# A change to a kernel

A Trainium2 kernel in raw Bass. Each change is traced through the code before it is run; then its result is given, and at the end why.

## The inputs

From the reference program:

~~~python
D_MODEL = 1024
BATCH = 1
SEQ = 128
DEPTH = 2
DEC_BATCH = 1
DEC_SEQ = 256
PAST_LEN = 128
GRID_W = 64
N_MIXERS = 2
N_LAYERS_A = (DEPTH + 1) // 2
N_LAYERS_B = DEPTH // 2
HD_A = 64
H_A = D_MODEL // (2 * HD_A)
H_B = 16
HD_B = D_MODEL // H_B
NA_KH = 8
NA_KW = 16
ROPE_BASE = 10000.0
N_GROUPS = 4
EXP_PER_GROUP = 8
N_EXPERTS = N_GROUPS * EXP_PER_GROUP
TOP_K = 2
D_EXPERT = 512
MOE_BLOCK = 128
Q_BLOCK = 128
LN_EPS = 1e-5
DEEPNORM_ALPHA = (2.0 * DEPTH) ** 0.25
DEEPNORM_BETA = (8.0 * DEPTH) ** -0.25
kernel_name = 'hybrid_diffattn_natten_hmoe_prefix_step'
_drawn_inputs = setup_inputs
def setup_inputs(seed: int = 0) -> dict:
    key = jax.random.key(seed)
    ks = jax.random.split(key, 26)
    f32 = jnp.float32
    D = D_MODEL
    def nrm(k, shape, scale):
        return jax.random.normal(k, shape, f32) * scale
    return {
        'x_prompt': nrm(ks[0], (BATCH, SEQ, D), 1.0),
        'x_sample': nrm(ks[1], (DEC_BATCH, DEC_SEQ, D), 1.0),
        'cache_a_k': nrm(ks[2], (DEC_BATCH, N_LAYERS_A, PAST_LEN, 2 * H_A, HD_A), 1.0),
        'cache_a_v': nrm(ks[3], (DEC_BATCH, N_LAYERS_A, PAST_LEN, H_A, 2 * HD_A), 1.0),
        'cache_b_k': nrm(ks[4], (DEC_BATCH, N_LAYERS_B, PAST_LEN, H_B, HD_B), 1.0),
        'cache_b_v': nrm(ks[5], (DEC_BATCH, N_LAYERS_B, PAST_LEN, H_B, HD_B), 1.0),
        'c': nrm(ks[6], (DEC_BATCH, D), 1.0),
        'c_ctx': nrm(ks[7], (D,), 1.0),
        'w_ada': nrm(ks[8], (DEPTH, D, 6 * D), 0.5 * D ** -0.5),
        'b_ada': nrm(ks[9], (DEPTH, 6 * D), 0.02),
        'ln_g': 1.0 + nrm(ks[10], (DEPTH, 2, D), 0.02),
        'ln_b': nrm(ks[11], (DEPTH, 2, D), 0.02),
        'w_qkv_a': nrm(ks[12], (N_LAYERS_A, D, 3 * D), D ** -0.5),
        'lam_a': nrm(ks[13], (N_LAYERS_A, 4, HD_A), 0.1),
        'subln_a': 1.0 + nrm(ks[14], (N_LAYERS_A, 2 * HD_A), 0.02),
        'w_o_a': nrm(ks[15], (N_LAYERS_A, D, D), DEEPNORM_BETA * D ** -0.5),
        'w_qkv_b': nrm(ks[16], (N_LAYERS_B, D, 3 * D), D ** -0.5),
        'rpb_b': nrm(ks[17], (N_LAYERS_B, H_B, 2 * NA_KH - 1, 2 * NA_KW - 1), 0.02),
        'w_o_b': nrm(ks[18], (N_LAYERS_B, D, D), DEEPNORM_BETA * D ** -0.5),
        'w_rg': nrm(ks[19], (DEPTH, D, N_GROUPS), D ** -0.5),
        'b_rg': nrm(ks[20], (DEPTH, N_GROUPS), 0.01),
        'w_re': nrm(ks[21], (DEPTH, D, N_EXPERTS), D ** -0.5),
        'b_re': nrm(ks[22], (DEPTH, N_EXPERTS), 0.01),
        'w_gate': nrm(ks[23], (DEPTH, N_EXPERTS, D, D_EXPERT), D ** -0.5),
        'w_up': nrm(ks[24], (DEPTH, N_EXPERTS, D, D_EXPERT), D ** -0.5),
        'w_down': nrm(ks[25], (DEPTH, N_EXPERTS, D_EXPERT, D), DEEPNORM_BETA * D_EXPERT ** -0.5),
    }
def setup_inputs(seed=0):
    import zlib
    import numpy as np
    out = dict(_drawn_inputs(seed))
    spreads = {}
    factors = {'cache_b_k': 6.238,
     'cache_b_v': 5.197,
     'lam_a': 8.0,
     'subln_a': 31.501,
     'rpb_b': 200.0,
     'b_rg': 54.463,
     'b_re': 64.0}
    for name, (base, spread) in spreads.items():
        noise = np.random.default_rng([zlib.crc32(name.encode()), seed]).standard_normal(out[name].shape)
        drawn = base * np.exp(spread * noise) if base else spread * noise
        out[name] = jnp.asarray(drawn.astype(out[name].dtype))
    for name, factor in factors.items():
        out[name] = (out[name] * factor).astype(out[name].dtype)
    return out
~~~

## The kernel

This version passes the check below. Parts that the changes do not touch are left out, as marked.

~~~python
from contextlib import ExitStack
import math
import numpy as np
import concourse.bass as bass
from concourse import mybir
P = 128
D = 1024
KD = D // P
NT = 3
LAYERS = 2
HEADS = 16
HD = 64
PAIRS = HEADS // 2
NE = 32
NG = 4
EPG = NE // NG
DE = 512
TOPK = 2
BUFS = 3
G = 4
BLK = P // G
FW = DE // G
W = 2 * FW
# ... lines 24 to 29 stand in the diff
POOL_CHUNKS = (3, 5)
CH = 2048
GRID_W = 64
NA_KH, NA_KW = 8, 16
ROWS = 256 // GRID_W
BM = 6
BREP = 8
SCALE = HD ** -0.5
ALPHA = (2.0 * LAYERS) ** 0.25
# ... lines 39 to 44 left out
I32 = mybir.dt.int32
# ... lines 46 to 48 left out
NTHR = NT * P // BLK
N_CUM = NE + BUFS
C_ID, C_POS, C_TRI, C_ONE, C_IOTA, C_TOK, C_ROPE, C_WIN, C_BASE, C_LOW, C_THR, C_SPARE, C_SKIP, C_PIECE, C_SEL, C_ZERO = np.cumsum(
    [0, P, P, P, P, P, NT, 2 * 2 * 32, GRID_W, N_CUM, NE, NTHR, 1, 1, 1, P]).tolist()
C_N = C_ZERO + P
T_LIST, T_CUM = 0, NE
T_NBLK = T_CUM + N_CUM
T_TRIP, T_NLD, T_NALL, T_PRE, T_BASE = (T_NBLK + i for i in (1, 2, 3, 4, 6))
T_N = T_BASE + N_CUM
def constants():
# ... lines 59 to 61 left out
    c[:, C_POS:C_POS + P] = p[None, :] % BLK
# ... lines 63 to 77 left out
    c[:, C_THR:C_THR + NTHR] = BLK * np.arange(NTHR)[None, :]
    c[:, C_BASE:C_BASE + N_CUM] = np.array(BASE)[np.arange(N_CUM) % BUFS][None, :]
    c[:, C_LOW:C_LOW + NE] = np.arange(NE)[None, :] - 1000.0
    c[:, C_SPARE] = TOPK * NT * P + 1 + p % BLK
    c[:, C_SKIP] = 2.0 * NT * P * (p % BLK)
    c[:, C_PIECE] = p // BLK
    for j in range(G):
        c[j, C_SEL + j * BLK:C_SEL + j * BLK + 2] = 1.0
    return c
def backbone_kernel(nc, x_prompt, x_sample, cache_a_k, cache_a_v, cache_b_k, cache_b_v, c, c_ctx,
# ... lines 88 to 91 left out
    with ctx:
        def sb(name, shape, dt=F32):
            return ctx.enter_context(nc.sbuf_tensor(name, shape, dt))
        def overlay(tensors):
            with ExitStack() as s:
                return [s.enter_context(nc.sbuf_tensor(n, shape, dt)) for n, shape, dt in tensors]
        def sem(name):
            return ctx.enter_context(nc.semaphore(name))
        def sem2(name):
            return [sem(f"{name}_{l}") for l in range(LAYERS)]
        cst = sb("cst", [P, C_ZERO])
        x = sb("x", [P, NT, D])
        modb = sb("modb", [P, 4, D])
        wr = sb("wr", [P, LAYERS, KD, NG + NE])
        br = sb("br", [P, LAYERS, NG + NE])
        condr = sb("condr", [P, 2, KD])
        cond = sb("cond", [P, KD, BLK])
        modT = sb("modT", [P, 2, 2, KD])
        lnc = sb("lnc", [P, 2, KD])
        nmr = sb("nmr", [P, NT])
        lamb = sb("lamb", [P, 4 * HD])
        lam = sb("lam", [P, 4])
        negm = sb("negm", [P, 2, 2])
        sums = sb("sums", [P, 2, 2, PAIRS])
        sqs = sb("sqs", [P, 2, 4])
        hvar = sb("hvar", [P, 4])
        hrs = sb("hrs", [P, 2, 4])
        htmp = sb("htmp", [P, 4])
        hpol = sb("hpol", [P, 4])
        subc = sb("subc", [P, KD])
        rsum = sb("rsum", [P, 2 * HEADS])
        st = sb("st", [P, 2, 6])
        mv = sb("mv", [P, NT, 2])
        var = sb("var", [P, 8])
        newt = sb("newt", [P, 8])
# ... lines 127 to 134 stand in the diff
        (ring,) = overlay([("ring", [P, BUFS * RING, CH], F32)])
        raw = ring[:, 0:RING, :]
        sb("raw_region", [P, RING * CH])
        qkv, hT, qT, kT, kctx, vctx, o = overlay([
            ("qkv", [P, NT, 3 * D], F32), ("hT", [P, KD, NT * P], F32), ("qT", [P, KD, NT * P], F32),
            ("kT", [P, KD, 4 * P], F32), ("kctx", [P, D], F32), ("vctx", [P, D], F32), ("o", [P, NT, D], F32)])
# ... lines 141 to 151 stand in the diff
        probT = [hTf[:, 768 * (2 + i):768 * (3 + i)].rearrange("p (h n) -> p h n", h=2) for i in range(2)]
        oT = qT
        lnb = kT[:, :, :].rearrange("p k n -> p (k n)").rearrange("p (v d) -> p v d", v=4)
        rt = kT[:, :, :].rearrange("p k n -> p (k n)")
        ypair = qkv[:, :, :].rearrange("p t n -> p (t n)").rearrange("p (s d) -> p s d", d=D)
        ysum = ypair[:, 2 * NT:3 * NT, :]
        ps_t = ctx.enter_context(nc.psum_tensor("ps", [P, 8 * 512], F32))
        ps = ps_t[:, :].rearrange("p (b n) -> p b n", b=8)
        def tile_ps(t):
            return ps_t[:, 1024 * t:1024 * (t + 1)]
        ident = cst[:, C_ID:C_ID + P]
        ones = cst[:, C_ONE:C_ONE + P]
# ... lines 164 to 170 stand in the diff
        st_land = [sem(f"st_land{i}") for i in range(RING)]
        st_free = sem("st_free")
        cond_rdy = sem("cond_rdy")
        mt_ps, mt_rdy, hp_act, hp_dve = sem("mt_ps"), sem("mt_rdy"), sem("hp_act"), sem("hp_dve")
        mbias_ld = sem("mbias_ld")
        mblk_saved = [sem(f"mblk_saved{i}") for i in range(2)]
        mblk_ev = sem("mblk_ev")
        mod_ld, mod_used, lnb_ld = sem("mod_ld"), sem("mod_used"), sem("lnb_ld")
        lam_rdy = sem("lam_rdy")
        pad_done, x2_done = sem("pad_done"), sem("x2_done")
        bias_ld, bias_rdy = sem("bias_ld"), sem("bias_rdy")
        ld_cond = sem("ld_cond")
        out_done = sem("out_done")
        ctx_ld = sem2("ctx_ld")
        h_rdy, hT_ps, hT_rdy = sem2("h_rdy"), sem2("hT_ps"), sem2("hT_rdy")
        qkv_done, qkv_ev = sem2("qkv_done"), sem2("qkv_ev")
        wo_done = sem2("wo_done")
        roped = sem("roped")
        qk_ps, qT_ev, kT_ev = sem2("qk_ps"), sem2("qT_ev"), sem2("kT_ev")
        sc_done, negm_rdy, exp_done, comb_done = sem2("sc_done"), sem2("negm_rdy"), sem2("exp_done"), sem2("comb_done")
        pT_done, pT_ev, pv_done, o_ev, o_rdy = sem2("pT_done"), sem2("pT_ev"), sem2("pv_done"), sem2("o_ev"), sem2("o_rdy")
        oT_ps, oT_rdy = sem2("oT_ps"), sem2("oT_rdy")
        xm_rdy, xmod_w, xT_ps, xT_rdy = sem2("xm_rdy"), sem2("xmod_w"), sem2("xT_ps"), sem2("xT_rdy")
        rt_pe, rt_dve, rt_act = sem2("rt_pe"), sem2("rt_dve"), sem2("rt_act")
        tab_rdy, tok_rdy, rt_free = sem2("tab_rdy"), sem2("tok_rdy"), sem2("rt_free")
# ... lines 196 to 202 stand in the diff
        sq_done, sq_rdy, hn_rdy = sem("sq_done"), sem("sq_rdy"), sem("hn_rdy")
        yg_ld = [[sem(f"yg_ld{l}_{t}") for t in range(NT)] for l in range(LAYERS)]
        x_rdy, y_half, nmr_rdy = sem2("x_rdy"), sem2("y_half"), sem("nmr_rdy")
        h_last, y_out = sem("h_last"), sem("y_out")
        QKV_A = KD
        WO0 = [QKV_A + 12 + 4 * KD]
        ADA1 = WO0[0] + WO_N
        QKV_B = ADA1 + KD
# ... lines 211 to 232 left out
        def wait_chunk(eng, n):
            eng.wait_ge(st_land[n % RING], 16 * (n // RING + 1))
        def table(eng, col, lo, hi):
            return eng.value_load(tabi[0:1, bass.ds(col, 1)] if not isinstance(col, int) else tabi[0:1, col:col + 1],
                                  min_val=lo, max_val=hi)
        def wait_apart(eng, step, s, value):
            eng.wait_ge(s, value)
            eng.sem_inc(step, 1)
# ... lines 241 to 246 left out
        def _(sp):
            def load_ada(i, k):
                n = ada_chunk(i, k)
                lo = (i % 3) * CH
                sp.wait_ge(st_free, n + 1)
                if k == 0:
                    sp.dma_start(mbias[:, i % 2, :], b_ada[i // 3, lo:lo + CH].rearrange("(j n) -> j n", j=G))\
                        .then_inc(mbias_ld, 16)
                sp.dma_start(raw[:, n % RING, :], w_ada[i // 3].rearrange("(p k) n -> p k n", k=KD)[:, k, lo:lo + CH])\
                    .then_inc(st_land[n % RING], 16)
            for k in range(KD):
                load_ada(0, k)
            for l in range(LAYERS):
                wq = w_qkv[l].rearrange("a (k p) n -> p (a k) n", k=KD)
                for cidx in range(12):
                    n = qkv_chunk(l, cidx)
                    g, ck = cidx // 4, cidx % 4
                    sp.wait_ge(st_free, n + 1)
                    if l and cidx < RING:
                        wait_apart(sp, sp_steps, *taken(0, n % RING, n_all))
                    sp.dma_start(raw[:, n % RING, :].rearrange("p (k n) -> p k n", k=2),
                                 wq[:, 2 * ck:2 * ck + 2, g * D:(g + 1) * D]).then_inc(st_land[n % RING], 16)
                    if l == 0:
                        for i, k in waves_of(cidx):
                            load_ada(i, k)
                wo = w_o[l].rearrange("a (k p) n -> p (a k) n" if l else "a (p k) n -> p (a k) n", k=KD)
                for c in range(WO_N):
                    n = WO0[l] + c
                    sp.wait_ge(st_free, n + 1)
# ... lines 276 to 281 stand in the diff
                    landed = i * 16
                    for s in range(RING):
                        if freed is None:
                            last = MOE0[l] - 1 - (MOE0[l] - 1 - s) % RING if i == 1 else MOE0[l] - 1 - (KD if l == 0 else 0)
                            sp.wait_ge(st_free, RING + last + 1)
                            if i:
                                sp.wait_ge(moe_land[l][s], landed)
                        else:
                            wait_apart(sp, sp_steps, *taken(l, s, freed))
                            sp.wait_ge(moe_land[l][s], landed)
                        dst = ring[:, base + s:base + s + 1, :] if isinstance(base, int) else ring[:, bass.ds(base + s, 1), :]
                        if s < GU:
                            src = (w_gate, w_up)[s % 2][l, bass.ds(e, 1)]
                            src = src.rearrange("a (p k) n -> p (a k) n", k=KD)[:, 4 * (s // 2):4 * (s // 2) + 4, :]
                            dst = dst.rearrange("p a (k n) -> p (a k) n", k=4)
                        else:
                            src = w_down[l, bass.ds(e, 1)]
                            src = src.rearrange("a (c m p) n -> p (a c) m n", c=2, m=2)[:, s - GU, :, :]
                            dst = dst.rearrange("p a (m n) -> p (a m) n", m=2)
                        sp.dma_start(dst, src).then_inc(moe_land[l][s], 16)
                sp.wait_ge(sel_rdy[l], 1)
                picks = [table(sp, T_PRE + i, 0, NE - 1) for i in range(2)]
                sp.wait_ge(out_done, 32 * (l + 1))
                for i in range(2):
# ... lines 306 to 312 stand in the diff
                load(2, table(sp, T_LIST + 2, 0, NE - 1), BASE[2], None)
                with sp.Fori(BUFS, n_load) as i:
                    load(i, table(sp, T_LIST + i, 0, NE - 1), table(sp, T_BASE + i, 0, 2 * RING),
                         table(sp, T_CUM - 1 + i, 0, NB))
                landed = n_load * 16
                for s in range(RING):
# ... lines 319 to 329 stand in the diff
                sp.dma_start(dst, x[:, t, :]).then_inc(y_out, 16)
# ... lines 331 to 336 stand in the diff
            pool.wait_ge(pad_done, 32)
            for hf in range(2):
                for r in range(BREP):
                    pool.dma_start(bpad[hf].rearrange("(h m) r n -> h m r n", m=BM)[:, :, r, 48:48 + 2 * NA_KW - 1],
                                   rpb_b[0, :, 5 - hf:5 - hf + BM, :]).then_inc(pad_done, 16)
            def rows(l, cnd, vec):
                return mdram[l, cnd:cnd + 1, vec * D:(vec + 1) * D].to_broadcast([P, D])
            def load_mod(l, stage):
# ... lines 345 to 347 left out
            def load_gates(l, stage):
                dst = modb if stage else lnb
                for cnd in range(2):
                    pool.dma_start(dst[:, cnd, :], rows(l, cnd, 3 * stage + 2)).then_inc(lnb_ld, 16)
            def load_affine(l, stage):
                dst = modb if stage else lnb
                for i, w in enumerate((ln_g, ln_b)):
                    pool.dma_start(dst[:, 2 + i, :], w[l, stage:stage + 1, :].to_broadcast([P, D])).then_inc(lnb_ld, 16)
            def chain(ins):
                pool.drain()
                return ins
            for l in range(LAYERS):
                ck, cv = ((cache_a_k, cache_a_v), (cache_b_k, cache_b_v))[l]
                if l == 0:
                    pool.wait_ge(st_free, RING + KD)
                pool.dma_start(kctx[:, :], ck[0, 0].rearrange("t h d -> t (h d)")).then_inc(ctx_ld[l], 16)
                pool.dma_start(vctx[:, :], cv[0, 0].rearrange("t h d -> t (h d)")).then_inc(ctx_ld[l], 16)
                if l == 1:
# ... lines 366 to 369 left out
                    for hf in range(2):
                        for qh in range(BREP):
                            src = bass.AP(tensor=bpad.tensor, offset=hf * HEADS * BM * BREP * P + 63 - 8 * qh,
# ... lines 373 to 377 left out
                pool.dma_start(nk[0, 0].rearrange("t h d -> t (h d)"), qkv[:, 0, D:2 * D]).then_inc(out_done, 16)
                pool.wait_ge(qkv_ev[l], 9)
                pool.dma_start(nv[0, 0].rearrange("t h d -> t (h d)"), qkv[:, 0, 2 * D:3 * D]).then_inc(out_done, 16)
# ... lines 381 to 384 left out
                def head_norm(q):
                    t, half = q // 2, q % 2
                    s0, ss, r = sums[:, t % 2, 0, 4 * half:4 * half + 4], sqs[:, half, :], hrs[:, half, :]
# ... lines 388 to 394 left out
                    ri = r.bitcast(I32)
                    chain(pool.tensor_scalar(ri, hvar[:, :].bitcast(I32), -0.5, float(0x5F3759DF), ALU.mult, ALU.add))
# ... lines 397 to 424 left out
                pool.wait_ge(out_done, 32 * (l + 1))
                pool.wait_ge(tok_rdy[l], 1)
                def gather(b):
                    later = not isinstance(b, int)
                    pool.tensor_copy(idx[:, :], toki[:, bass.ds(b, 1)] if later else toki[:, b:b + 1])\
                        .then_inc(idx_rdy[l], 1)
                    wait_apart(pool, pool_steps, idx_rdy[l], b + 1)
                    pool.indirect_dma_start(out=xg[:, :], out_offset=None, in_=xmod.rearrange("r (j w) -> (r j) w", j=G),
# ... lines 433 to 447 stand in the diff
                gather(0)
                pool.wait_ge(tab_rdy[l], 1)
# ... lines 450 to 463 stand in the diff
        @block.scalar
        def _(act):
            small = 0
            def load(dst, src):
                nonlocal small
                act.dma_start(dst, src).then_inc(ld_small, 16)
                small += 16
            act.dma_start(condr[:, 0, :], c_ctx.rearrange("(p k) -> p k", k=KD)).then_inc(ld_cond, 16)
            act.dma_start(condr[:, 1, :], c[0].rearrange("(p k) -> p k", k=KD)).then_inc(ld_cond, 16)
            act.dma_start(cst[:, :], consts[:, 0:C_ZERO]).then_inc(ld_x, 16)
# ... lines 474 to 478 left out
            load(lamb[:, :], lam_a.rearrange("a f d -> a (f d)").to_broadcast([P, 4 * HD]))
            for r in range(P // 16):
                load(subc[16 * r:16 * (r + 1), :], subln_a[0].rearrange("(b k) -> b k", k=KD))
            def take_ada(i):
                act.wait_ge(st_free, RING + ada_chunk(i, KD - 1) + 1)
# ... lines 484 to 487 left out
                act.activation(mst[:, i % 2, :], ps[:, ADA_BANK[i], :], ACT.Copy).then_inc(mblk_ev, 1)
                if i:
                    act.wait_ge(mblk_ev, i + 1)
                    lo = (i % 3) * CH
                    for c in range(2):
                        act.dma_start(mdram[i // 3, c, lo:lo + CH].rearrange("(j n) -> j n", j=G), mst[c:P:BLK, i % 2, :])\
                            .then_inc(mblk_saved[i % 2], 16)
                if i == 3:
                    for r, w in enumerate((ln_g, ln_b)):
                        act.dma_start(mst[2 + r:2 * BLK:BLK, 1, :], w[0, 1].rearrange("(j n) -> j n", j=2)).then_inc(lnc_ld, 16)
# ... lines 498 to 506 left out
            def load_wr(dst, src):
                act.dma_start(dst, src).then_inc(ld_wr, 16)
            for l in range(LAYERS):
                for w, lo, hi in ((w_rg, 0, NG), (w_re, NG, NG + NE)):
                    rows = w[l].rearrange("(j r h b) n -> b r j h n", j=G, h=2, b=G)
                    for b in range(G):
                        for j in range(G):
                            load_wr(wr[b * BLK:(b + 1) * BLK, l, 2 * j:2 * j + 2, lo:hi], rows[b, :, j])
                load_wr(br[:, l, 0:NG], b_rg[l:l + 1, :].to_broadcast([P, NG]))
                load_wr(br[:, l, NG:], b_re[l:l + 1, :].to_broadcast([P, NE]))
            act.wait_ge(lam_rdy, 1)
            act.activation(lam[:, 2:4], lam[:, 0:2], ACT.Exp).then_inc(lam_rdy, 1)
            def take_transposed(dst, done, ready, tiles=range(NT)):
                for t in tiles:
                    act.wait_ge(done, t + 1)
                    act.activation(dst[:, :, t * P:(t + 1) * P], tile_ps(t).rearrange("p (k n) -> p k n", k=KD),
                                   ACT.Copy).then_inc(ready, 1)
            for l in range(LAYERS):
# ... lines 525 to 529 left out
                for g in range(3):
                    for t in range(NT):
                        if t < NT - 1:
                            act.wait_ge(qkv_done[l], 2 * g + t + 1)
                        else:
                            act.wait_ge(st_free, RING + qkv_chunk(l, 4 * g + 3) + 1)
                        act.activation(qkv[:, t, g * D:(g + 1) * D], tile_ps(t), ACT.Copy).then_inc(qkv_ev[l], 1)
# ... lines 537 to 579 left out
                for h in range(2):
                    act.wait_ge(xT_ps[l], NT + h)
                    act.activation(qT[:, 4 * h:4 * h + 4, 2 * P:3 * P], ps[:, 4 + h, :].rearrange("p (k n) -> p k n", k=4),
                                   ACT.Copy).then_inc(xT_rdy[l], 1)
                rx = rt[:, 64:64 + 15]
                act.wait_ge(rt_dve[l], 2)
                act.activation(rx, rx, ACT.Exp).then_inc(rt_act[l], 1)
                if l == 0:
# ... lines 588 to 606 stand in the diff
                    for t in range(2):
                        act.activation(x[:, t, :], x[:, t, :], ACT.Identity, bias=nmr[:, t:t + 1], scale=rstd[:, t:t + 1])\
                            .then_inc(h_rdy[1], 1)
        @block.tensor
        def _(pe):
            mm = nc.tensor.matmul
            pe.sem_inc(st_free, RING)
            for l in range(LAYERS):
# ... lines 615 to 617 left out
            def ada_wave(i, k):
                if k == 2:
                    pe.wait_ge(mbias_ld, 16 * (i + 1))
                if k == KD - 1:
                    for j in range(G):
                        mm(ps[j * BLK:(j + 1) * BLK, ADA_BANK[i], :], cst[0:G, C_SEL + j * BLK:C_SEL + (j + 1) * BLK],
                           mbias[:, i % 2, :], start=False, stop=False)
                n = ada_chunk(i, k)
                wait_chunk(pe, n)
                for j in range(G):
                    ins = mm(ps[j * BLK:(j + 1) * BLK, ADA_BANK[i], :], cond[:, k, :],
                             raw[:, n % RING, j * 512:(j + 1) * 512], start=(k == 0), stop=(k == KD - 1))
# ... lines 630 to 640 left out
            def project(lhs, nk, k0, slot, last, tile_done):
                for kk in range(nk):
                    k = k0 + kk
                    for t in range(NT):
                        for hf in range(2):
                            ins = mm(ps[:, 2 * t + hf, :], lhs[:, k, t * P:(t + 1) * P],
                                     raw[:, slot, kk * D + hf * 512:kk * D + (hf + 1) * 512],
# ... lines 648 to 658 left out
            def turn_mod(i, bank):
                for kk in range(4):
                    ins = nc.tensor.transpose(ps[:, bank, kk * P:(kk + 1) * P], mst[:, i, kk * P:(kk + 1) * P], ident)
# ... lines 662 to 664 left out
            for l in range(LAYERS):
# ... lines 666 to 675 left out
                for g in range(3):
                    if g:
                        pe.wait_ge(qkv_ev[l], 3 * g)
                    for ck in range(4):
                        n = qkv_chunk(l, 4 * g + ck)
                        wait_chunk(pe, n)
                        project(hT, 2, 2 * ck, n % RING, ck == 3, qkv_done[l])
# ... lines 683 to 694 left out
                for j in range(PAIRS):
# ... lines 696 to 702 left out
                    kin = [qkv[:, 0, D + j * P:D + (j + 1) * P], kctx[:, j * P:(j + 1) * P],
                           qkv[:, 1, D + j * P:D + (j + 1) * P], qkv[:, 2, D + j * P:D + (j + 1) * P]]
# ... lines 705 to 709 left out
                def values(t, i, lo, hi):
                    if t == 0:
                        return qkv[:, 0, 2 * D + lo:2 * D + hi]
                    return vctx[:, lo:hi] if i == 0 else qkv[:, i, 2 * D + lo:2 * D + hi]
                maps = 1 if l == 0 else 2
                def scores(u):
# ... lines 716 to 723 left out
                    if biased:
                        m0 = (2 - 2 * (t - 1)) * GRID_W
                        for h in range(2):
                            at = (2 * j + h) * BM * GRID_W + m0
                            ins = mm(ps[:, 2 * (u % 2) + h, P:keys[t]], ident, btab[:, at:at + ROWS * GRID_W],
# ... lines 729 to 777 left out
                def wo_tile(t):
                    for c in range(WO_N):
# ... lines 780 to 782 left out
                        for kk in range(2):
                            k = 2 * c + kk
                            for hf in range(2):
                                ins = mm(ps[:, 2 * t + hf, :], oT[:, k, t * P:(t + 1) * P],
                                         raw[:, n % RING, kk * D + hf * 512:kk * D + (hf + 1) * 512],
# ... lines 788 to 814 left out
                if l == 0:
                    pe.wait_ge(ld_wr, 16 * LAYERS * (2 * G * G + 2))
# ... lines 817 to 828 left out
                a_all = rt[:, 384:480].rearrange("p (t e) -> p t e", t=NT)
# ... lines 830 to 833 left out
                mm(ps[0:NE, 3, P:P + NE], ones[0:1, 0:NE], rt[0:1, 1400:1400 + NE], start=True, stop=True)
                mm(ps[0:NE, 3, P + NE:P + NE + 1], rt[0:1, 1400:1400 + NE], ones[0:1, 0:1], start=True, stop=True)\
# ... lines 836 to 842 left out
                mm(ps[0:NE, 4, 0:2], rt[0:NE, 1440:1440 + NE], rt[0:NE, 600:602], start=True, stop=True)
                mm(ps[:, 4, 2:3], ones[0:NE, :], rt[0:NE, 601:602], start=True, stop=True)
                mm(ps[:, 3, 0:NE], rt[0:NE, 640:768], rt[0:NE, 1440:1440 + NE], start=True, stop=True).then_inc(rt_pe[l], 1)
                waves(7, 8)
                pe.wait_ge(rt_dve[l], 4)
                mm(ps[0:1, 2, T_LIST:T_LIST + NE], cst[0:NE, C_TOK:C_TOK + 1], rt[0:NE, 800:832], start=True, stop=True)
                mm(ps[0:1, 2, T_CUM:T_CUM + N_CUM], rt[0:NE, 600:601], rt[0:NE, 2304:2304 + N_CUM], start=True, stop=True)
                mm(ps[0:1, 2, T_NBLK:T_NBLK + 1], rt[0:NE, 600:601], ones[0:NE, 0:1], start=True, stop=True)\
# ... lines 851 to 853 left out
                for i in range(2 * NT):
                    pe.wait_ge(rt_dve[l], 5 + i)
                    ins = mm(ps[:, 1, 0:NBX], rt[:, 2400 + i * P:2400 + (i + 1) * P],
                             rt[:, 3200 + i * NBX:3200 + (i + 1) * NBX], start=(i == 0), stop=(i == 2 * NT - 1))
# ... lines 858 to 860 left out
                n_trip = table(pe, T_TRIP, 1, (NE + BUFS) // BUFS)
                def gate_up(b, slot, landed):
                    pe.wait_ge(xs_rdy[l], b + 1)
                    for half in range(2):
                        for s in (2 * half, 2 * half + 1):
                            pe.wait_ge(moe_land[l][s], landed)
                        w = ring[:, slot + 2 * half:slot + 2 * half + 2, :]
                        for kk in range(4):
                            k = 4 * half + kk
                            for j in range(G):
                                at = kk * DE + j * FW
                                ins = mm(ps[j * BLK:(j + 1) * BLK, 1, 0:W].rearrange("p (a n) -> p a n", a=2), xs[:, k, :],
                                         w[:, :, at:at + FW], start=(k == 0), stop=(k == KD - 1))
                        ins.then_inc(gu_used[l], 1)
                def transpose_h(b):
                    pe.wait_ge(hp_rdy[l], b + 1)
                    nc.tensor.transpose(ps[:, 3, 0:P], hp[:, :], ident).then_inc(ht_done[l], 1)
                def down(b, slot, landed):
                    pe.wait_ge(hm_rdy[l], b + 1)
                    pe.wait_ge(yo_rdy[l], b + 1)
                    for c in range(2):
                        pe.wait_ge(moe_land[l][GU + c], landed)
                        for q in range(2):
                            for j in range(G):
# ... lines 885 to 888 left out
                with pe.Fori(0, n_trip) as trip:
                    for turn in range(BUFS):
                        at = trip * BUFS + turn
# ... lines 892 to 899 left out
        def _(dve):
            v = nc.vector
            def chain(ins):
                dve.drain()
                return ins
            v.memset(cond[:, :, :], 0.0).then_inc(cond_zero, 1)
            for l in range(LAYERS):
                dve.sem_inc(yo_rdy[l], 1)
# ... lines 908 to 930 left out
            def rsqrt(r, a, tmp, pol):
                chain(v.tensor_scalar(r.bitcast(I32), a.bitcast(I32), -0.5, float(0x5F3759DF), ALU.mult, ALU.add))
# ... lines 933 to 947 left out
            def layer_norm_rows(l):
                dve.wait_ge(lnb_ld, 64 * (2 * l + 1))
                for t in range(NT):
# ... lines 951 to 953 left out
                    else:
                        dve.wait_ge(st_free, RING + MOE0[l] - (KD if l == 0 else 0))
# ... lines 956 to 965 left out
                    v.tensor_tensor(o[:, t, :].rearrange("p (j b r) -> p j r b", j=G, b=KD),
                                    t1[:, :].rearrange("p (j r b) -> p j r b", j=G, b=KD),
                                    modb[:, sc + 1, :].rearrange("p (j r b) -> p j r b", j=G, b=KD),
# ... lines 969 to 979 left out
            def take_experts(l, t):
                dve.wait_ge(y_half[l], t + 1)
                chain(v.scalar_tensor_tensor(ysum[:, t, :], ypair[:, 2 * t + 1, :], gatew[:, 1, t:t + 1], ysum[:, t, :],
# ... lines 983 to 996 left out
            for l in range(LAYERS):
                if l == 0:
                    for g in range(2):
                        dve.wait_ge(qkv_ev[l], 3 * (g + 1))
                        for t in range(1, NT):
                            hv = qkv[:, t, g * D:(g + 1) * D].rearrange("p (h a b j) -> p h a b j", a=2, b=2, j=16)\
                                .rearrange("p h a b j -> p (h a) b j")
                            tb = C_ROPE + (t - 1) * 64
                            cosb = cst[:, tb:tb + 32].unsqueeze(1).to_broadcast([P, HEADS, 32])\
                                .rearrange("p h (a j) -> p h a j", a=2)
                            sinb = cst[:, tb + 32:tb + 64].unsqueeze(1).to_broadcast([P, HEADS, 32])\
# ... lines 1008 to 1017 left out
                else:
                    dve.wait_ge(bias_ld, 32 * BREP)
                    for f in range(12):
                        part = btab[:, f * 512:(f + 1) * 512].rearrange("p (a n) -> p a n", n=GRID_W)
                        v.tensor_tensor(part, part, cst[:, C_WIN:C_WIN + GRID_W].unsqueeze(1).to_broadcast([P, 8, GRID_W]),
# ... lines 1023 to 1045 left out
                def take_o(q):
                    t, half = q // 2, q % 2
# ... lines 1048 to 1050 left out
                    else:
                        s0 = sums[:, t % 2, 0, 4 * half:4 * half + 4]
                        chain(v.scalar_tensor_tensor(var[:, 0:4], s0, EPS, s0, ALU.mult, ALU.mult))
                        chain(v.tensor_tensor(var[:, 0:4], var[:, 0:4], sqs[:, half, :], ALU.add))
                        rsqrt(scale, var[:, 0:4], newt[:, 0:4], newt[:, 4:8])
                    v.tensor_tensor(o[:, t, half * 512:(half + 1) * 512].rearrange("p (h d) -> p h d", h=4),
                                    ps[:, 6 + half, :].rearrange("p (h d) -> p h d", h=4),
                                    scale.unsqueeze(2).to_broadcast([P, 4, P]), ALU.mult)
                    dve.drain()
                    dve.sem_inc(o_ev[l], 1)
                    if half:
                        dve.sem_inc(o_rdy[l], 1)
                def normalise(u):
# ... lines 1064 to 1068 left out
                    v.tensor_tensor(e, e, r.unsqueeze(2).to_broadcast([P, 2, keys[t]]), ALU.mult).then_inc(comb_done[l], 1)
# ... lines 1070 to 1103 left out
                if l == 0:
                    take_o(5)
                    for t in range(NT):
                        dve.wait_ge(oT_ps[l], t + 1)
                        v.tensor_tensor(oT[:, :, t * P:(t + 1) * P], tile_ps(t).rearrange("p (k n) -> p k n", k=KD),
                                        subc[:, :].unsqueeze(2).to_broadcast([P, KD, P]), ALU.mult).then_inc(oT_rdy[l], 1)
                fold(l, 0)
                layer_norm_rows(l)
                def col(a, n):
                    return rt[:, a:a + n]
# ... lines 1114 to 1116 left out
                iota = cst[:, C_IOTA:C_IOTA + P]
                def b3(a, n):
                    return a.unsqueeze(2).to_broadcast([P, NT, n])
                def iota3(n):
                    return iota[:, 0:n].unsqueeze(1).to_broadcast([P, NT, n])
                def first_max(vals, n, mx, one):
                    tmp = col(288, NT * n).rearrange("p (t n) -> p t n", t=NT)
                    low = cst[:, C_LOW:C_LOW + n].unsqueeze(1).to_broadcast([P, NT, n])
# ... lines 1125 to 1132 left out
                def one_row(a, n):
                    return rt[0:1, a:a + n]
                def first_of(vals, n, best, at):
# ... lines 1136 to 1139 left out
                    chain(v.tensor_reduce(at, tmp, AX, ALU.min))
                best, picked, seen = one_row(1290, 1), one_row(1292, 2), one_row(1340, NE)
                dve.wait_ge(lg_rdy[l], 1)
                dve.wait_ge(ld_wr, 16 * LAYERS * (2 * G * G + 2))
# ... lines 1144 to 1146 left out
                chain(v.scalar_tensor_tensor(seen.rearrange("p (g n) -> p g n", g=NG),
                                             one_row(1336, NG).unsqueeze(2).to_broadcast([1, NG, EPG]), -BIG,
# ... lines 1149 to 1155 left out
                chain(v.tensor_tensor(lg[:, 1:], ps[:, 6, 36:NT * 36].rearrange("p (t n) -> p t n", t=NT - 1),
                                      br[:, l, :].unsqueeze(1).to_broadcast([P, NT - 1, 36]), ALU.add))
# ... lines 1158 to 1162 left out
                chain(v.tensor_tensor(e4, e4, pen.unsqueeze(3).to_broadcast([P, NT, NG, EPG]), ALU.add))
# ... lines 1164 to 1174 left out
                cnt = rt[0:NE, 590:591]
                chain(v.tensor_copy(cnt, ps[0:NE, 5, 0:1]))
                chain(v.tensor_scalar(rt[0:NE, 608:608 + NTHR], cst[0:NE, C_THR:C_THR + NTHR], cnt, None, ALU.is_lt))
                chain(v.tensor_reduce(rt[0:NE, 600:601], rt[0:NE, 608:608 + NTHR], AX, ALU.add))
                v.tensor_copy(rt[0:NE, 601:602], rt[0:NE, 608:609])
                v.tensor_scalar(rt[0:NE, 640:768], cst[0:NE, C_ONE:C_ONE + P], rt[0:NE, 600:601], None, ALU.mult)
                dve.wait_ge(key_ps[l], 1)
                chain(v.tensor_copy(rt[0:NE, 1436:1437], ps[0:NE, 3, P + NE:P + NE + 1]))
                chain(v.tensor_scalar(rt[0:NE, 1440:1440 + NE], ps[0:NE, 3, P:P + NE], rt[0:NE, 1436:1437], None, ALU.is_gt))
                dve.sem_inc(rt_dve[l], 1)
                dve.wait_ge(rt_pe[l], 3)
                first_b, ordn, used = rt[0:NE, 604:605], rt[0:NE, 605:606], rt[0:NE, 601:602]
                chain(v.tensor_copy(rt[0:NE, 604:606], ps[0:NE, 4, 0:2]))
                v.tensor_scalar(rt[0:NE, 800:832], iota[0:NE, 0:NE], ordn, used, ALU.is_equal, ALU.mult)
                dve.wait_ge(x2_done, l + 1)
                v.tensor_scalar(rt[0:NE, 2304:2304 + N_CUM], iota[0:NE, 0:N_CUM], ordn, 1.0, ALU.subtract, ALU.is_gt)
# ... lines 1191 to 1194 left out
                chain(v.tensor_scalar(col(768, NE), ps[:, 3, 0:NE], float(BLK), None, ALU.mult))
                chain(v.tensor_tensor(sp_, sp_, col(768, NE).unsqueeze(1).to_broadcast([P, NT, NE]), ALU.add))
                for k, one in enumerate((e1, e2)):
                    chain(v.tensor_tensor(one, one, sp_, ALU.mult))
                    chain(v.tensor_reduce(col(1184, 2 * NT).rearrange("p (t k) -> p t k", k=2)[:, :, k], one, AX, ALU.add))
                chain(v.tensor_copy(sloti[:, :], col(1184, 2 * NT)))
                si = rt[:, 2000:2000 + 12].bitcast(I32)
                v.tensor_single_scalar(si[:, 0:6], sloti[:, :], BLK.bit_length() - 1, op=ALU.arith_shift_right)
                chain(v.tensor_single_scalar(si[:, 6:12], sloti[:, :], BLK - 1, op=ALU.bitwise_and))
                sf = col(2016, 12)
                chain(v.tensor_copy(sf, si))
# ... lines 1206 to 1212 stand in the diff
                    v.tensor_scalar(col(3200 + i * NBX, NBX), iota[:, 0:NBX], sf[:, i:i + 1],
# ... lines 1214 to 1229 stand in the diff
                chain(v.tensor_scalar(di, ps[0:1, 4, 2:3], BUFS - 1.0, 43.0, ALU.add, ALU.mult))
                v.tensor_scalar(more, count, 1.0, None, ALU.add)
                chain(v.tensor_single_scalar(di, di, 7, op=ALU.arith_shift_right))
                chain(v.tensor_copy(trips, di))
                chain(v.scalar_tensor_tensor(spare, trips, float(BUFS), count, ALU.mult, ALU.subtract))
                chain(v.tensor_scalar(one_row(1500, N_CUM), iota[0:1, 0:N_CUM], more, 0.0, ALU.subtract, ALU.max))
                chain(v.tensor_scalar(one_row(1500, N_CUM), one_row(1500, N_CUM), spare, None, ALU.min))
                v.tensor_copy(tabi[:, T_TRIP:T_NLD], trips)
                v.tensor_scalar(tabi[:, T_NLD:T_NALL], count, BUFS + 1.0, None, ALU.max)
                dve.wait_ge(rt_pe[l], 4)
                v.tensor_copy(tabi[:, 0:T_CUM], ps[0:1, 2, 0:T_CUM])
                v.tensor_tensor(tabi[:, T_CUM:T_NBLK], ps[0:1, 2, T_CUM:T_NBLK], one_row(1500, N_CUM), ALU.add)
                v.tensor_copy(tabi[:, T_NBLK:T_TRIP], ps[0:1, 2, T_NBLK:T_TRIP])
                chain(v.tensor_scalar(tabi[:, T_NALL:T_PRE], ps[0:1, 2, T_NBLK:T_TRIP], spare, None, ALU.add))
# ... lines 1244 to 1252 left out
                n_blk = table(dve, T_NBLK, 24, NB)
                def take_x(b):
                    later = not isinstance(b, int)
                    dve.wait_ge(gath[l], b * 16 + 16)
                    if not (not later and b == 0):
                        dve.wait_ge(gu_used[l], b * 2 + 2)
                    v.transpose(xs[:, :, :].rearrange("p k n -> p (k n)"), xg[:, :]).then_inc(xs_rdy[l], 1)
                def hidden(b):
                    dve.wait_ge(sg_rdy[l], b + 1)
                    v.tensor_tensor(hp[:, :], sg[:, :], ps[:, 1, FW:W], ALU.mult).then_inc(hp_rdy[l], 1)
                def take_y(b):
                    dve.wait_ge(dn_used[l], b * 2 + 4)
                    if not (isinstance(b, int) and b == 0):
                        dve.wait_ge(y_wr[l], b * 16)
                    v.tensor_copy(yo[:, :], ps[:, 5, 0:WD]).then_inc(yo_rdy[l], 1)
# ... lines 1268 to 1273 left out
                with dve.Fori(1, n_blk) as b:
                    body(b)
                dve.drain()
                dve.sem_inc(xs_rdy[l], BUFS - 2)
                dve.sem_inc(hp_rdy[l], BUFS - 1)
                dve.sem_inc(yo_rdy[l], BUFS - 2)
# ... lines 1280 to 1308 left out
def kernel(**inputs):
# ... lines 1310 to 1315 left out
    for name in _INS:
        a = _np.ascontiguousarray(inputs[name])
        arrays[f"in_{name}_dram"] = a
        args.append(nc.dram_tensor(f"in_{name}_dram", a.shape, _mybir.dt.from_np(a.dtype), kind="ExternalInput").ap())
    a = constants()
    arrays["in_consts_dram"] = a
    args.append(nc.dram_tensor("in_consts_dram", a.shape, _mybir.dt.from_np(a.dtype), kind="ExternalInput").ap())
    for i, shape in enumerate(_OUTS):
        args.append(nc.dram_tensor(f"out_{i}_dram", shape, _mybir.dt.float32, kind="ExternalOutput").ap())
# ... lines 1325 to 1327 left out
~~~

## The check

Each version is built for the chip and then run in the instruction-level simulator with its race detector on. The run must end, and the outputs must be finite and agree with the reference within bounds. A version can fail by a data race, a semaphore race, a deadlock, NaN or inf, wrong values, a read of memory that it has not written, or a refusal by the build. The simulator fills memory that was never written with NaN and refuses most reads of bytes that still belong to an earlier tile. The race detector takes semaphore waits and drains, with what follows from them, as order. Queue order serves between TensorE's matmuls and transposes, except in the row-tile case below; on another engine it does not order a compute instruction's write after an earlier compute instruction's read, whatever the distance. It also counts as data races, when nothing orders them, two engines on one PSUM bank and 32-partition quadrant, reads included; two matmuls from different row tiles of one tiling mode into one bank and quadrant; and two Pool instructions in which different Q7 cores both read or both write the same 16 partitions, the cores being counted from each operand's start partition. A wait on an engine's compute instruction covers its earlier compute instructions. Most reads of SBUF or PSUM bytes last written under another tensor's name are refused, padding included.

## Change 1, to the kernel above

~~~diff
--- before.py
+++ after.py
@@ -24,6 +24,7 @@
 WD = D // G
 NB = (NT * P * TOPK + NE * (BLK - 1)) // BLK
 NBX = NB + 2
+YROWS = -(-NBX * BLK // P) * P
 RING = 6
 BASE = (RING, 0, 2 * RING)
 GU, DN = 4, 2
@@ -127,8 +128,6 @@
         rstd = sb("rstd", [P, 8])
         gatew = sb("gatew", [P, 2, NT])
         sloti = sb("sloti", [P, 2 * NT], I32)
-        rowi = sb("rowi", [P, NBX], I32)
-        idy = sb("idy", [P, 1], I32)
         toki = sb("toki", [P, NBX], I32)
         idx = sb("idx", [P, 1], I32)
         tabi = sb("tabi", [1, T_N], I32)
@@ -141,11 +140,11 @@
         sb("large_region", [P, 2 * RING * CH])
         rope, t1 = overlay([("rope", [P, 4, 512], F32), ("t1", [P, D], F32)])
         (btab,) = overlay([("btab", [P, HEADS * BM * GRID_W], F32)])
-        yo, xs, xg, sg, hp, hm, _, mst, mbias = overlay([
+        yo, xs, xg, sg, hp, hm, _, mst, mbias, zrow = overlay([
             ("yo", [P, WD], F32), ("xs", [P, KD, BLK], F32), ("xg", [P, WD], F32),
             ("sg", [P, FW], F32), ("hp", [P, FW], F32), ("hm", [P, G, BLK], F32),
             ("small_gap", [P, 3136 - (WD + KD * BLK + WD + 3 * FW)], F32), ("mst", [P, 2, 512], F32),
-            ("mbias", [G, 2, 512], F32)])
+            ("mbias", [G, 2, 512], F32), ("zrow", [P, 512], F32)])
         sb("small_region", [P, 6144])
         hTf = hT[:, :, :].rearrange("p k n -> p (k n)")
         prob = [hTf[:, 768 * i:768 * (i + 1)].rearrange("p (h n) -> p h n", h=2) for i in range(2)]
@@ -164,7 +163,7 @@
         tri = cst[:, C_TRI:C_TRI + P]
         mdram = nc.dram_tensor("mdram", (LAYERS, 2, 6 * D), F32).ap()
         xmod = nc.dram_tensor("xmod", (NT * P, D), F32).ap()
-        ybuf = nc.dram_tensor("ybuf", (TOPK * NT * P + BLK, D), F32).ap()
+        ybuf = nc.dram_tensor("ybuf", (YROWS, D), F32).ap()
         bpad = nc.dram_tensor("bpad", (2, HEADS * BM, BREP, P), F32).ap()
         ld_small = sem("ld_small")
         ld_x, ld_wr, cond_zero, lnc_ld = sem("ld_x"), sem("ld_wr"), sem("cond_zero"), sem("lnc_ld")
@@ -196,7 +195,8 @@
         lg_rdy, sel_rdy, key_rdy, key_ps = sem2("lg_rdy"), sem2("sel_rdy"), sem2("key_rdy"), sem2("key_ps")
         moe_land = [[sem(f"moe_land{l}_{i}") for i in range(RING)] for l in range(LAYERS)]
         gu_used, dn_used = sem2("gu_used"), sem2("dn_used")
-        idx_rdy, idy_rdy, gath = sem2("idx_rdy"), sem2("idy_rdy"), sem2("gath")
+        idx_rdy, gath = sem2("idx_rdy"), sem2("gath")
+        zero_rdy, y_zero = sem("zero_rdy"), sem("y_zero")
         xs_rdy, hp_rdy, ht_done, sg_rdy, hm_rdy = sem2("xs_rdy"), sem2("hp_rdy"), sem2("ht_done"), sem2("sg_rdy"), sem2("hm_rdy")
         yo_rdy, y_wr = sem2("yo_rdy"), sem2("y_wr")
         pool_steps, sp_steps = sem("pool_steps"), sem("sp_steps")
@@ -276,6 +276,9 @@
                     sp.dma_start(raw[:, n % RING, :].rearrange("p (k n) -> p k n", k=2),
                                  wo[:, 2 * c:2 * c + 2, :]).then_inc(st_land[n % RING], 16)
                 if l == 0:
+                    sp.wait_ge(zero_rdy, 1)
+                    sp.dma_start(ybuf.rearrange("(p a) (h d) -> p (a h) d", p=P, d=512),
+                                 zrow[:, :].unsqueeze(1).to_broadcast([P, 2 * YROWS // P, 512])).then_inc(y_zero, 16)
                     for k in range(KD):
                         load_ada(5, k)
                 def load(i, e, base, freed):
@@ -306,7 +309,6 @@
                     load(i, picks[i], BASE[i], None)
                 sp.wait_ge(tab_rdy[l], 1)
                 n_load = table(sp, T_NLD, BUFS + 1, NE)
-                n_blk = table(sp, T_NBLK, 24, NB)
                 n_all = table(sp, T_NALL, 24, NB + BUFS - 1)
                 sp.wait_ge(xmod_w[l], 16 * NT)
                 sp.wait_ge(rt_free[l], 1)
@@ -319,11 +321,6 @@
                     wait_apart(sp, sp_steps, moe_land[l][s], landed)
                 for s in range(RING):
                     sp.sem_inc(moe_land[l][s], 16 * (BUFS - 1))
-                wait_apart(sp, sp_steps, y_wr[l], n_blk * 16)
-                for t in range(NT):
-                    sp.dma_start(ypair[:, 2 * t:2 * t + 2, :],
-                                 ybuf[0:2 * NT * P, :].rearrange("(s t p) d -> p t s d", s=TOPK, p=P)[:, t])\
-                        .then_inc(yg_ld[l][t], 16)
             for t in range(NT):
                 sp.wait_ge(x_rdy[1], t + 1)
                 dst = y_prompt[0] if t == 0 else y_sample[0, (t - 1) * P:t * P, :]
@@ -331,6 +328,7 @@
             sp.wait_ge(y_out, 16 * NT)
         @block.gpsimd
         def _(pool):
+            pool.memset(zrow[:, :], 0.0).then_inc(zero_rdy, 1)
             for hf in range(2):
                 pool.dma_start(bpad[hf], consts[0:HEADS * BM, C_ZERO:C_ZERO + P].unsqueeze(1)
                                .to_broadcast([HEADS * BM, BREP, P])).then_inc(pad_done, 16)
@@ -433,15 +431,6 @@
                                             in_offset=bass.IndirectOffsetOnAxis(ap=idx[:, 0:1], axis=0),
                                             bounds_check=G * NT * P - 1, oob_is_err=False)\
                         .then_inc(gath[l], 16)
-                def store(b):
-                    wait_apart(pool, pool_steps, yo_rdy[l], b + 2)
-                    pool.tensor_copy(idy[:, :], rowi[:, bass.ds(b, 1)] if not isinstance(b, int) else rowi[:, b:b + 1])\
-                        .then_inc(idy_rdy[l], 1)
-                    wait_apart(pool, pool_steps, idy_rdy[l], b + 1)
-                    pool.indirect_dma_start(out=ybuf.rearrange("r (j w) -> (r j) w", j=G),
-                                            out_offset=bass.IndirectOffsetOnAxis(ap=idy[:, 0:1], axis=0),
-                                            in_=yo[:, :], in_offset=None,
-                                            bounds_check=G * (TOPK * NT * P + 1) - 1, oob_is_err=False).then_inc(y_wr[l], 16)
                 def next_gather(b):
                     pool.wait_ge(xs_rdy[l], b + 1)
                     gather(b + 1)
@@ -450,14 +439,22 @@
                 n_blk = table(pool, T_NBLK, 24, NB)
                 next_gather(0)
                 next_gather(1)
-                store(0)
                 with pool.Fori(1, n_blk) as b:
                     next_gather(b + 1)
-                    store(b)
                 if l == 0:
                     load_affine(l, 1)
                 wait_apart(pool, pool_steps, gath[l], n_blk * 16 + 32)
                 wait_apart(pool, pool_steps, y_wr[l], n_blk * 16)
+                n_load = table(pool, T_NLD, BUFS + 1, NE)
+                for s in range(RING):
+                    wait_apart(pool, pool_steps, moe_land[l][s], n_load * 16)
+                for t in range(NT):
+                    for k in range(TOPK):
+                        at = TOPK * t + k
+                        pool.indirect_dma_start(out=ypair[:, at, :], out_offset=None, in_=ybuf,
+                                                in_offset=bass.IndirectOffsetOnAxis(ap=sloti[:, at:at + 1], axis=0),
+                                                bounds_check=YROWS - 1, oob_is_err=False)\
+                            .then_inc(yg_ld[l][t], 16)
                 if l == 0:
                     pool.wait_ge(x_rdy[0], NT)
             pool.wait_ge(out_done, 16 * 4)
@@ -588,19 +585,24 @@
                     take_ada(5)
                 act.wait_ge(tab_rdy[l], 1)
                 n_blk = table(act, T_NBLK, 24, NB)
+                if l == 0:
+                    act.wait_ge(y_zero, 16)
                 def body(b):
                     act.wait_ge(gu_used[l], read_up(b))
                     act.activation(sg[:, :], ps[:, 1, 0:FW], ACT.Silu).then_inc(sg_rdy[l], 1)
                     act.wait_ge(ht_done[l], b + 1)
                     act.activation(hm[:, :, :], ps[:, 3, 0:P].rearrange("p (j n) -> p j n", j=G), ACT.Copy)\
                         .then_inc(hm_rdy[l], 1)
+                    act.wait_ge(yo_rdy[l], b + 2)
+                    dst = ybuf.rearrange("(b t) (j w) -> b j t w", t=BLK, j=G)[bass.ds(b, 1) if not isinstance(b, int) else slice(b, b + 1)]
+                    act.dma_start(dst.rearrange("o j t w -> (o j) t w"), yo[:, :]).then_inc(y_wr[l], 16)
                 body(0)
                 with act.Fori(1, n_blk) as b:
                     body(b)
                 act.wait_ge(dn_used[l], n_blk * 2 + 2)
                 act.sem_inc(hm_rdy[l], BUFS - 1)
                 for t in range(NT):
-                    act.wait_ge(yg_ld[l][t], 16)
+                    act.wait_ge(yg_ld[l][t], 16 * TOPK)
                     act.activation(ysum[:, t, :], ypair[:, 2 * t, :], ACT.Copy, scale=gatew[:, 0, t:t + 1]).then_inc(y_half[l], 1)
                 if l == 0:
                     act.wait_ge(nmr_rdy, 1)
@@ -1206,7 +1208,7 @@
                 rowf = col(2032, 2 * NT)
                 for k in range(TOPK):
                     v.tensor_scalar(rowf.rearrange("p (t k) -> p t k", k=TOPK)[:, :, k], cst[:, C_TOK:C_TOK + NT],
-                                    1.0 + k * NT * P, None, ALU.add)
+                                    1.0, None, ALU.add)
                 dve.drain()
                 for i in range(2 * NT):
                     v.tensor_scalar(col(2400 + i * P, P), cst[:, C_POS:C_POS + P], sf[:, 6 + i:7 + i], None, ALU.is_equal)
@@ -1214,16 +1216,12 @@
                                     rowf[:, i:i + 1], ALU.is_equal, ALU.mult).then_inc(rt_dve[l], 1)
                 chain(v.memset(xg[:, :], 0.0))
                 dve.wait_ge(rt_pe[l], 5)
-                val, empty, half, tok = (rt[:, 3600 + i * NBX:3600 + (i + 1) * NBX] for i in range(4))
+                val, empty, tok = (rt[:, 3600 + i * NBX:3600 + (i + 1) * NBX] for i in range(3))
                 chain(v.tensor_scalar(val, ps[:, 1, 0:NBX], -1.0, None, ALU.add))
-                v.tensor_scalar(empty, val, 0.0, None, ALU.is_lt)
-                chain(v.tensor_scalar(half, val, float(NT * P), -float(NT * P), ALU.is_ge, ALU.mult))
-                chain(v.tensor_tensor(tok, val, half, ALU.add))
-                chain(v.scalar_tensor_tensor(tok, empty, cst[:, C_SKIP:C_SKIP + 1], tok, ALU.mult, ALU.add))
+                chain(v.tensor_scalar(empty, val, 0.0, None, ALU.is_lt))
+                chain(v.scalar_tensor_tensor(tok, empty, cst[:, C_SKIP:C_SKIP + 1], val, ALU.mult, ALU.add))
                 chain(v.tensor_scalar(tok, tok, 0.0, float(G), ALU.max, ALU.mult))
                 v.tensor_scalar(toki[:, :], tok, cst[:, C_PIECE:C_PIECE + 1], None, ALU.add).then_inc(tok_rdy[l], 1)
-                chain(v.scalar_tensor_tensor(half, empty, cst[:, C_SPARE:C_SPARE + 1], val, ALU.mult, ALU.add))
-                v.tensor_scalar(rowi[:, :], half, float(G), cst[:, C_PIECE:C_PIECE + 1], ALU.mult, ALU.add)
                 count, trips, spare, more = (one_row(a, 1) for a in (2045, 2046, 2047, 2048))
                 di = one_row(2044, 1).bitcast(I32)
                 v.tensor_copy(count, ps[0:1, 4, 2:3])
~~~

### Trace

1. The diff, hunk by hunk.
 - `YROWS` is added. NB = (768 + 32·31)//32 = 55, NBX = 57, 57·32 = 1824, so YROWS = 15·128 = 1920.
 - `rowi` and `idy` are removed.
 - `zrow` [P, 512] joins the small overlay after `mbias`.
 - `ybuf` becomes (1920, 1024).
 - Semaphores: `idy_rdy` goes; `zero_rdy` and `y_zero` arrive.
 - SP: a zero fill of `ybuf` at l == 0; `n_blk`, the `y_wr` wait and the three `yg_ld` loads go.
 - Pool: a memset of `zrow`; `store` goes; six indirect gathers by `sloti` arrive.
 - ACT: a `y_zero` wait; a plain DMA of `yo` per block; `yg_ld` waits for 32.
 - DVE: `rowf` loses k·NT·P; `half` and `rowi` go.

2. Space. WD = 256, KD·BLK = 256, FW = 128. The first six names take 256+256+256+128+128+128 = 1152 floats; the gap is 3136 − (768 + 384) = 1984, giving 3136. Then `mst` 1024 → 4160, `mbias` 1024 → 5184, `zrow` 512 → 5696, below `small_region` 6144. The removed tensors only free space.

3. Does anything else overlay the small region's floats 5184..5696? Each overlay exits its stack, so the next starts at the same base. The small overlay is followed by `sb("small_region")`, and no other overlay is printed there. `large_region` is reserved earlier. `zrow` therefore has its bytes to itself, under its own name. The memset is Pool's first instruction; its increment is on it; SP waits `zero_rdy` ≥ 1. Closed.

4. Zero fill shapes. `ybuf.rearrange("(p a) (h d) -> p (a h) d", p=P, d=512)`: a = 15, h = 2, (a h) has strides 1024 and 512, so they merge: 30 × 512. The source is [P, 30, 512] with step 0; 2·YROWS//P = 30. A source may repeat. Dim 0 is the partition. k = 16, with 30 descriptors for each of 8 partitions per engine, far below 65,535. The fill covers all 1920 rows.

5. Does SP block on anything circular? `zero_rdy` comes from Pool before its first wait. Closed.

6. Is the fill ordered before every later `ybuf` write? ACT waits `y_zero` ≥ 16 at l == 0 before body(0). At l == 1 the ACT stream already passed it. Pool's gathers follow `y_wr` waits, whose DMAs were issued after that wait; order carries through.

7. The new ACT store: `wait_ge(yo_rdy[l], b + 2)`. DVE seeds `yo_rdy` with 1, and `take_y(b)` makes it b + 2. For b = 0 the wait is 2, met by take_y(0). For b = 1 it is 3. DVE's `take_y(b)` waits `y_wr` ≥ 16b, so only one store is in flight and every count is unambiguous. `down(b)` waits `yo_rdy` ≥ b + 1.

8. Could the final `dve.sem_inc(yo_rdy[l], BUFS - 2)` confuse ACT's waits? After the last take_y, b = n_blk − 1, the count is n_blk + 1, exactly ACT's last wait value. The extra 1 is issued after a drain, behind that increment. The earlier Pool wait had the same value but used `wait_apart`, which increments `pool_steps` after the wait. The question is whether ACT's wait needs such a step: a semaphore race is a wait that different increments can meet. Here n_blk + 1 is first met by take_y(n_blk − 1) alone; the additional increment is later on the same engine after a drain, so it cannot be what meets the wait. ACT also waits on `gu_used`, `ht_done` and such plainly in the same body, and `hp_rdy` and `xs_rdy` get tail increments too with PE and Pool plain waits (`pool.wait_ge(xs_rdy[l], b + 1)`). Closed by the drain before the increments.

9. Does ACT waiting for `yo_rdy` inside body(b) deadlock? take_y(b) waits `dn_used` ≥ 2b + 4. The seed of `dn_used` is unprinted, though ACT's tail wait `dn_used >= n_blk*2 + 2` agrees with a seed of 2: after down(b) the value is 2b + 4. down(b) needs hm_rdy ≥ b + 1, which ACT issued before the store wait. It also needs `yo_rdy` ≥ b + 1, from take_y(b−1). DVE's body order is left out: if it does hidden(b+1) before take_y(b), hidden(b+1) needs sg_rdy ≥ b + 2, which ACT produces in body(b+1), now after waiting for take_y(b). That would be a cycle. The printed clues: `Fori(1, n_blk)` and no trailing take_y after the loop: `dve.drain()` follows `body(b)` directly. All of take_x, hidden, take_y can therefore finish within body(b); take_x(b) waits gu_used 2b + 2, ahead of xs for b. ACT likewise does sg(b) then hm(b) in one body. With tail increments of `hp_rdy` BUFS − 1 = 2 and `xs_rdy` and `yo_rdy` 1, counts are: hp n_blk, plus 2; `yo` 1 + n_blk, plus 1 = n_blk + 2; xs n_blk + 1, plus 1. These say that by loop end DVE did n_blk hiddens and n_blk take_ys, the same index range, so hidden(b) and take_y(b) share a body.

10. PE side: does PE run gate_up(b+1) before down(b), and what does ACT's `read_up(b)` require? `read_up` is unprinted. If PE does gate_up(b+1) before down(b), bank 1 requires hp(b) read already; that needs no ACT work beyond sg(b). Transpose and down for b need hp(b) and hm(b), both given before ACT's store. PE's padding blocks beyond n_blk run off the tail increments; they need `hm_rdy` + 2 from ACT, after `dn_used` ≥ 2·n_blk + 2, reachable without them. No cycle.

11. The store's destination. `"(b t) (j w) -> b j t w"`, t = 32, j = 4: b = 60 blocks; slice [1, 4, 32, 256], then `"o j t w -> (o j) t w"` gives [4, 32, 256], o being size 1. Source `yo[:, :]` is [128, 256]. Element counts agree, 32768, and order is partition j·32 + t, which matches the PE column-tile layout `ps[j * BLK...]`. Shapes differ, [4,32,256] against [128,256]. The printed kernel has such pairs: `mst[c:P:BLK...]` is [4,512] against [4,512], equal; `raw` loads rearrange to match; the `lnc` one takes two rows against [2,512]; `load_wr` uses `rows[b,:,j]` with "r h n" equal to [32,2,n]. Merging (o j) under a register offset is fine since o has one entry. Whether DMA compares shapes or element totals, the Trainium skill does not say; the engine-count rule takes the slowest dims of each side (4 and 128) separately, so dims that differ are legal in hardware: k = 4. Data descriptors are 1 KiB.

12. Which row holds a pair's result? `sloti` = block·32 + position: `arith_shift_right` by 5 gives the block, `& 31` the position. Block b's row t lands at `ybuf` row 32b + t = sloti. Gather `at = TOPK * t + k` matches the column (t k) of `sloti`, and `ypair[:, at, :]` matches the old 2t:2t+2 slots. Each gather moves D floats per row, bounds 1919. Good.

13. Unwritten rows: each slot has block < n_blk, stored. Empty positions within a block: tokens use index ≥ C_SKIP, row p%32 = 0 gives skip 0, val −1 → max 0 → token 0; others out of bounds keep earlier `xg`, memset to 0. For p%32 = r: −1 + 768r, times 4 ≥ 3068 > 1535, skipped for r ≥ 1. Finite.

14. `rowf` is now token + 1 for both k; `val` = token, `tok` = val. Two entries per slot never collide since slots are unique. `tok` moved from 3600+3·57 to +2·57, no overlap.

15. Gather's write into `ypair` (qkv's 9216 floats, whose address is in ring slots of `raw_region`/`large_region`?). qkv starts after `raw`, overlapping ring slots 6 on. Pool waits `moe_land[l][s]` ≥ n_load·16 for all six; SP adds 32 after its own `wait_apart(..., landed)`. So could the Pool wait be met by different increments? SP's tail increment follows its wait at n_load·16, so that level was reached by DMAs. But the ring's reads by PE must precede the gathers: `y_wr` ≥ 16·n_blk implies down(n_blk − 1) finished, covering earlier TensorE reads. Padding trips still read ring slots. Previously SP's `yg_ld` loads waited `y_wr` and had `taken(...)` waits too, only over loads, so padding matmuls were present then as well; their slot choice uses BASE by turn, and for them the tail reads of `ring` would race with ypair writes if base 6 were involved. T_CUM with `spare` accounts for padding as extra one-block turns after the last expert, and the old SP waits did not include n_all either before the loads. Only layer 1's `taken(0, n % RING, n_all)` does so, for raw slots 0..5: the passing code places padding on bases 0 and 12 and never on base 6, since `max(i − more, 0)` min spare only adds turns after the last expert, and turn 0 of a trip is never such a turn. The prior order, `y_wr` then ypair, is the same order now.

16. Pool's added wait and SP's tail `sem_inc(moe_land, 32)`: is an increment unordered with Pool's wait? SP's increments run when SP passed n_load·16, while Pool may still wait at that value; value only rises, and the level was met by the landing DMAs. The old code used SP itself for this, guarded with `wait_apart`, whose `sp_steps` increment separates wait from increment. Pool's wait concerns a semaphore also incremented by 16·(BUFS − 1) after SP has observed n_load·16, so the satisfying increments are unique, as in step 8.

17. Next-layer reuse. `sloti` is written by DVE at l = 1 after Pool's gathers at l = 0: these finish before ACT's `y_half`, DVE's take_experts follows. `yo` rewritten at l = 1 after `y_wr`. `ybuf` at l = 1: ACT's stores come after its `yg_ld` waits. Pool reading `sloti` is ordered through `tok_rdy`, incremented on DVE later than the chained `sloti` copy.

18. `table(pool, T_NLD...)` reads `tabi` after `tab_rdy`; is `tabi` rewritten at l = 1 before Pool reads? DVE needs `yg_ld`, issued after the read. Closed.

19. Weighing. Nothing printed yields a failure. Riskiest is ACT's store against DVE's body order, closed by the tail counts; next the store's [4,32,256] against [128,256] shapes, and the unprinted padding slots. The forecast is a pass.

Verdict before the run: it passes the check (chance of passing: 68 in 100).

### Result

The version passed the check. It also gave the right result on a Trainium2 chip.

## Why change 1 passed

A near version read memory that it had not written, or went out of bounds:

~~~text
RuntimeError: Attempt to read data for sbuf tensor zrow (id: 57) accessed memory that's potentially conflicting with
  - t1 (line 98, 
~~~

From that version to this one:

~~~diff
--- before.py
+++ after.py
@@ -141,10 +141,9 @@
         rope, t1 = overlay([("rope", [P, 4, 512], F32), ("t1", [P, D], F32)])
         (btab,) = overlay([("btab", [P, HEADS * BM * GRID_W], F32)])
-        yo, xs, xg, sg, hp, hm, _, zrow, _, mst, mbias = overlay([
+        yo, xs, xg, sg, hp, hm, _, mst, mbias, zrow = overlay([
             ("yo", [P, WD], F32), ("xs", [P, KD, BLK], F32), ("xg", [P, WD], F32),
             ("sg", [P, FW], F32), ("hp", [P, FW], F32), ("hm", [P, G, BLK], F32),
-            ("small_gap", [P, 2048 - (WD + KD * BLK + WD + 3 * FW)], F32), ("zrow", [P, D], F32),
-            ("small_gap2", [P, 3136 - 2048 - D], F32), ("mst", [P, 2, 512], F32),
-            ("mbias", [G, 2, 512], F32)])
+            ("small_gap", [P, 3136 - (WD + KD * BLK + WD + 3 * FW)], F32), ("mst", [P, 2, 512], F32),
+            ("mbias", [G, 2, 512], F32), ("zrow", [P, 512], F32)])
         sb("small_region", [P, 6144])
         hTf = hT[:, :, :].rearrange("p k n -> p (k n)")
@@ -279,6 +278,6 @@
                 if l == 0:
                     sp.wait_ge(zero_rdy, 1)
-                    sp.dma_start(ybuf.rearrange("(a p) d -> p a d", p=P),
-                                 zrow[:, :].unsqueeze(1).to_broadcast([P, YROWS // P, D])).then_inc(y_zero, 16)
+                    sp.dma_start(ybuf.rearrange("(p a) (h d) -> p (a h) d", p=P, d=512),
+                                 zrow[:, :].unsqueeze(1).to_broadcast([P, 2 * YROWS // P, 512])).then_inc(y_zero, 16)
                     for k in range(KD):
                         load_ada(5, k)
@@ -447,4 +446,7 @@
                 wait_apart(pool, pool_steps, gath[l], n_blk * 16 + 32)
                 wait_apart(pool, pool_steps, y_wr[l], n_blk * 16)
+                n_load = table(pool, T_NLD, BUFS + 1, NE)
+                for s in range(RING):
+                    wait_apart(pool, pool_steps, moe_land[l][s], n_load * 16)
                 for t in range(NT):
                     for k in range(TOPK):
~~~

The fragile place is where `zrow` lies. Each `overlay` call releases its addresses on return, so `rope`/`t1`, `btab` and the small list share one base, later covered by `small_region`. In floats per partition, `rope` is 0 to 2047 and `t1` 2048 to 3071. The near version's gap ends at 2048, so its `zrow`, 1024 wide, lay exactly on `t1`.

Pool clears `zrow` as its first instruction. SP reads it only after layer 0's W_o loads are issued. ACT's writes of `t1` can fall between. The message names that pair: a read of `zrow` on bytes conflicting with `t1`. The rule is the check's: most reads of bytes last written under another name are refused.

In the passing version `zrow` follows `mbias`: 3136 + 1024 + 1024 = 5184, to 5695, past `t1`, `mst` and `mbias` and inside 6144. A width of D would end at 6208, hence `[P, 512]` and the `(h d)` fill.

`btab`, 6144 floats, still covers `zrow`, but it is loaded for layer 1. By then `act.wait_ge(y_zero, 16)` precedes layer 0's stores, and Pool has waited on `y_wr[0]`. The near run says nothing about the added `moe_land` waits.

The trace in hindsight. The forecast was right, but the riskiest place was missed. Step 3 is false: "no other overlay is printed there" and "`zrow` therefore has its bytes to itself". Two are printed just above, `rope`/`t1` and `btab`; `btab` spans floats 0 to 6143 and covers `zrow`'s 5184 to 5695. Step 2's sums are right, and they are what clears `t1`.

Step 11 says "The printed kernel has such pairs"; every pair it lists has equal shapes. The pass settles that doubt: `[4, 32, 256]` from `[128, 256]` is accepted.

Steps 9 and 10 rested on the left-out DVE and PE bodies and `read_up`, step 15 on unprinted lines about padding slots; no deadlock or race was reported there.

To carry over. When a tensor is added to an overlay list, compute its float range against every overlay sharing that base, and check which name last writes those bytes between its fill and its last read.
